# A change to a kernel

A Trainium2 kernel in Tile. Each change is traced through the code before it is run; then its result is given, and at the end why.

## The inputs

From the reference program:

~~~python
D_MODEL = 1024
BATCH = 1
SEQ = 1024
DEPTH = 1
N_HEADS = 16
HEAD_DIM = D_MODEL // N_HEADS
D_ATTN = N_HEADS * HEAD_DIM
BLOCK_Q = 128
SB_SCALE = HEAD_DIM ** -0.5
POOL_WINDOWS = (2, 4, 8, 16)
N_POOL_GROUPS = len(POOL_WINDOWS)
D_POOL = D_MODEL
POOL_GROUP_DIM = D_POOL // N_POOL_GROUPS
SPLITS = (D_ATTN, D_ATTN, D_ATTN, D_ATTN, D_POOL, D_POOL, D_MODEL, D_MODEL)
IN_COLS = sum(SPLITS)
EPS = 1e-6
kernel_name = "hybrid_stickbreak_pool_block"
_drawn_inputs = setup_inputs
def setup_inputs(seed: int = 0) -> dict:
    key = jax.random.key(seed)
    ks = jax.random.split(key, 13)
    f32 = jnp.float32
    nrm = lambda k, shape, s: jax.random.normal(k, shape, f32) * s
    return {
        "x": nrm(ks[0], (BATCH, SEQ, D_MODEL), 1.0),
        "c": nrm(ks[1], (BATCH, D_MODEL), 1.0),
        "norm_gain": 1.0 + nrm(ks[2], (DEPTH, D_MODEL), 0.05),
        "w_ada": nrm(ks[3], (DEPTH, D_MODEL, 3 * D_MODEL), 0.5 * D_MODEL ** -0.5),
        "b_ada": nrm(ks[4], (DEPTH, 3 * D_MODEL), 0.01),
        "w_in": nrm(ks[5], (DEPTH, D_MODEL, IN_COLS), D_MODEL ** -0.5),
        "pool_w": nrm(ks[6], (DEPTH, N_POOL_GROUPS, POOL_GROUP_DIM, POOL_GROUP_DIM), POOL_GROUP_DIM ** -0.5),
        "pool_scale": 1.0 + nrm(ks[7], (DEPTH, D_POOL), 0.1),
        "w_branch_a": nrm(ks[8], (DEPTH, D_ATTN, D_MODEL), D_ATTN ** -0.5),
        "w_branch_b": nrm(ks[9], (DEPTH, D_POOL, D_MODEL), D_POOL ** -0.5),
        "w_out": nrm(ks[10], (DEPTH, D_MODEL, D_MODEL), D_MODEL ** -0.5),
        "final_gain": 1.0 + nrm(ks[11], (D_MODEL,), 0.05),
    }
def setup_inputs(seed=0):
    import zlib
    import numpy as np
    out = dict(_drawn_inputs(seed))
    spreads = {}
    factors = {'norm_gain': 5.294, 'b_ada': 8.0, 'pool_scale': 5.329}
    for name, (base, spread) in spreads.items():
        noise = np.random.default_rng([zlib.crc32(name.encode()), seed]).standard_normal(out[name].shape)
        drawn = base * np.exp(spread * noise) if base else spread * noise
        out[name] = __import__('jax').numpy.asarray(drawn.astype(out[name].dtype))
    for name, factor in factors.items():
        out[name] = (out[name] * factor).astype(out[name].dtype)
    return out
~~~

## The kernel

This version passes the check below.

~~~python
from contextlib import ExitStack
import concourse.bass as bass
import concourse.tile as tile
from concourse import mybir
from concourse._compat import with_exitstack
from concourse.masks import make_identity
F32 = mybir.dt.float32
F32R = mybir.dt.float32r
AF = mybir.ActivationFunctionType
ALU = mybir.AluOpType
PSUM = bass.MemoryType.PSUM
P = 128
D = 1024
S = 1024
KB = D // P
NP = 8
QUANTA = (56, 56, 56, 56, 56, 56, 56, 52)
MA_AT = (6, 12, 18, 24, 24, 24, 24, 24)
HD = 64
EPS = 1e-6
WINDOWS = (2, 4, 8, 16)
CQ, CK, CV, CZA, CU, CZB, CMA, CMB = (8 * i for i in range(8))
@with_exitstack
def block_kernel(ctx, tc, a, out):
    nc = tc.nc
    v, act, gp = nc.vector, nc.scalar, nc.gpsimd
    def pool(name, **kw):
        return tc.tile_pool(name=name, bufs=1, reuse_waits="tile", **kw)
    const = ctx.enter_context(pool("const"))
    big = ctx.enter_context(pool("big"))
    wts = ctx.enter_context(pool("wts"))
    dram = ctx.enter_context(tc.tile_pool(name="dram", bufs=1, space=bass.MemoryType.DRAM))
    psp = ctx.enter_context(tc.tile_pool(name="psp", bufs=2, space=PSUM))
    def bank(tag, name):
        return psp.tile([P, 512], F32, tag=tag, name=name)
    ga_d = dram.tile([NP, P, 2, S], F32, name="ga_d")
    sa_d = dram.tile([KB, P, S], F32, name="sa_d")
    g_d = dram.tile([1, D], F32, name="g_d")
    v_d = dram.tile([8, P, D], F32, name="v_d")
    sb_d = dram.tile([KB, P, S], F32, name="sb_d")
    mb_d = dram.tile([KB, P, S], F32, name="mb_d")
    ident = const.tile([P, P], F32, name="ident")
    make_identity(nc, ident)
    ones = const.tile([P, P], F32, name="ones")
    gp.memset(ones, 1.0)
    mhalf = const.tile([P, 8], F32, name="mhalf")
    gp.memset(mhalf, -0.5)
    vecs = const.tile([P, 40], F32, name="vecs")
    nc.sync.dma_start(vecs, a["vecs"])
    c_v, gain_v, psc_v = vecs[:, 0:8], vecs[:, 8:16], vecs[:, 16:24]
    bada_v = vecs[:, 24:40]
    pinned = [False]
    def order(op):
        def issue(*args, **kw):
            ins = op(*args, **kw)
            if pinned[0]:
                tc.keep_in_program_order(ins)
        return issue
    mm = order(nc.tensor.matmul)
    def transpose(dst, src):
        order(nc.tensor.transpose)(dst, src, ident)
    def split(src, shape, pl, tag, bufs, hi_eng, lo_eng, name):
        hl = pl.tile([shape[0], 2] + list(shape[1:]), F32R, tag=tag, bufs=bufs, name=name)
        hi, lo = hl[:, 0], hl[:, 1]
        copy_to(hi_eng, hi, src)
        lo_eng.tensor_tensor(lo, src, hi.bitcast(F32), op=ALU.subtract)
        return hi, lo
    def copy_to(eng, dst, src):
        if eng is act:
            act.copy(dst, src)
        elif eng is gp:
            gp.tensor_scalar(dst, src, 1.0, 0.0, op0=ALU.mult, op1=ALU.add)
        else:
            v.tensor_copy(dst, src)
    def load_w(src, name, hi_eng, lo_eng):
        raw = wts.tile([P, KB, P], F32, tag="raw", bufs=2, name=name + "_raw")
        nc.sync.dma_start(raw.rearrange("p k c -> p (k c)"), src)
        return split(raw, [P, KB, P], wts, "whl", 2, hi_eng, lo_eng, name)
    def mm3(ps, whl, mhl, kbs, mov, first=True, last=True):
        (wh, wl), (mh, ml) = whl, mhl
        n = len(kbs)
        for i, kb in enumerate(kbs):
            for j, (w, m) in enumerate(((wh, mh), (wh, ml), (wl, mh))):
                mm(
                    ps, w[:, kb], mov(m, kb),
                    start=first and i == 0 and j == 0, stop=last and i == n - 1 and j == 2,
                )
    hT = big.tile([P, 2, KB, S], F32R, tag="hm", bufs=1, name="hT")
    h_hi, h_lo = hT[:, 0], hT[:, 1]
    def hmov(sh):
        return lambda m, kb: m[:, kb, sh * 512:sh * 512 + 512]
    def project(ct, name, use, he, le):
        whl = load_w(a["w_in"][ct], name, he, le)
        for sh in range(2):
            ps = bank("pj", f"{name}_{sh}")
            mm3(ps, whl, (h_hi, h_lo), range(KB), hmov(sh))
            use(sh, ps)
    def sigmoid_out(pl, bufs, dst, name):
        def use(sh, ps):
            sg = pl.tile([P, 512], F32, tag="sg", bufs=bufs, name=f"{name}_sg{sh}")
            act.activation(sg, ps, AF.Sigmoid)
            act.dma_start(dst[:, sh * 512:sh * 512 + 512], sg)
        return use
    early = ExitStack()
    first = early.enter_context(pool("first"))
    with pool("init") as init:
        sig = const.tile([P, 8], F32, name="csig")
        act.activation(sig, c_v, AF.Sigmoid)
        sc = const.tile([P, 8], F32, name="csilu")
        v.tensor_mul(sc, c_v, sig)
        affb = const.tile([P, 8], F32, name="affb")
        v.scalar_tensor_tensor(affb, bada_v[:, 8:16], 1.0, gain_v, ALU.add, ALU.mult)
        mod = [init.tile([P, 2], F32, name=f"mod{kb}") for kb in range(KB)]
        xs = [init.tile([P, D], F32, name=f"x{sb}") for sb in range(4)]
        def load(dst, src):
            tc.keep_in_program_order(nc.sync.dma_start(dst, src))
        def load_x(sb):
            if sb in (4, 6):
                pr = init.tile([P, 2, D], F32, tag="wa", bufs=3, name=f"x{sb}")
                xs.extend([pr[:, 0], pr[:, 1]])
            load(xs[sb], a["x"][sb * P:(sb + 1) * P, :])
        def norm_x(sb):
            st = init.tile([P, 4], F32, tag="st", bufs=4, name=f"st{sb}")
            junk = init.tile([P, D], F32, tag="junk", bufs=1, name=f"junk{sb}")
            act.activation(junk, xs[sb], AF.Square, accum_out=st[:, 0:1])
            gp.tensor_scalar(st[:, 1:2], st[:, 0:1], 1.0 / D, EPS, op0=ALU.mult, op1=ALU.add)
            gp.tensor_tensor(st[:, 2:3], st[:, 1:2], mhalf[:, 0:1], op=ALU.pow)
            v.tensor_scalar_mul(xs[sb], xs[sb], st[:, 2:3])
        was = {}
        def load_mod(kb, parts=1):
            was[kb] = init.tile([P, KB, 2 * P], F32, tag="wa", bufs=3, name=f"wa{kb}")
            n = KB // parts
            for i in range(parts):
                load(was[kb][:, i * n:i * n + n].rearrange("p k c -> p (k c)"), a["w_mod"][kb][:, i * n * 2 * P:(i + 1) * n * 2 * P])
        def modulation(kb):
            if kb == KB:
                return
            wa = was.pop(kb)
            nv = KB if kb < NA else 6
            acc = init.tile([P, 2 * P], F32, tag="acc", bufs=2, name=f"acc{kb}")
            v.tensor_scalar_mul(acc, wa[:, 0], sc[:, 0:1])
            for k in range(1, nv):
                v.scalar_tensor_tensor(acc, wa[:, k], sc[:, k:k + 1], acc, ALU.mult, ALU.add)
            parts = [acc]
            for k in range(nv, KB):
                acg = init.tile([P, 2 * P], F32, tag="acg", bufs=2, name=f"acg{kb}_{k}")
                gp.tensor_scalar_mul(acg, wa[:, k], sc[:, k:k + 1])
                parts.insert(0, acg)
            mps = bank("av", f"mps{kb}")
            for i in range(2):
                for k, part in enumerate(parts):
                    mm(mps[:, i:i + 1], part[:, i * P:(i + 1) * P], ones[:, 0:1], start=k == 0, stop=k == len(parts) - 1)
            order(act.activation)(mod[kb][:, 0:1], mps[:, 0:1], AF.Identity, bias=bada_v[:, kb:kb + 1])
            order(act.activation)(mod[kb][:, 1:2], mps[:, 1:2], AF.Identity, bias=affb[:, kb:kb + 1], scale=gain_v[:, kb:kb + 1])
        xts = {}
        def turn_x(sh, kb):
            pt = xts[sh, kb] = bank("tr", f"xt{sh}_{kb}")
            for i in range(4):
                transpose(pt[:, i * P:(i + 1) * P], xs[4 * sh + i][:, kb * P:(kb + 1) * P])
        def make_h(sh, kb, lo_eng):
            hf = init.tile([P, 512], F32, tag="hf", bufs=3, name=f"hf{sh}_{kb}")
            order(act.activation)(hf, xts.pop((sh, kb)), AF.Identity, bias=mod[kb][:, 0:1], scale=mod[kb][:, 1:2])
            sl = slice(sh * 512, sh * 512 + 512)
            order(act.copy)(h_hi[:, kb, sl], hf)
            lo_eng.tensor_sub(h_lo[:, kb, sl], hf, h_hi[:, kb, sl].bitcast(F32))
        NA = 6
        tags = ("pj", "pj", "z", "z", "av", "tr")
        def first_w(i):
            raw = wts.tile([P, KB, P], F32, tag="raw", bufs=2, name=f"wmb{i}_raw")
            load(raw.rearrange("p k c -> p (k c)"), a["w_in"][CMB + i])
            pl, tag, n = (first, "whl0", NA) if i < NA else (wts, "whl", 2)
            hl = pl.tile([P, 2, KB, P], F32R, tag=tag, bufs=n, name=f"wmb{i}")
            order(act.copy)(hl[:, 0], raw)
            gp.tensor_sub(hl[:, 1], raw, hl[:, 0].bitcast(F32))
            return hl[:, 0], hl[:, 1]
        use = [sigmoid_out(first, 3, sb_d[i], f"mb{i}") for i in range(KB)]
        load_mod(0, 2)
        for sb in range(4):
            load_x(sb)
            norm_x(sb)
        whl, accs = [], [bank(t, f"mba{i}") for i, t in enumerate(tags)]
        h = (h_hi, h_lo)
        pinned[0] = True
        for kb in range(KB + 1):
            kp, sl = kb - 1, slice(0, 512)
            for kind in ("wm" if kb == 0 else "mw"):
                if kind == "m" and kb + 1 < KB:
                    load_mod(kb + 1)
                if kind == "w" and kb < NA:
                    whl.append(first_w(kb))
            todo = [(i, k) for i in range(min(kb, NA)) for k in range(0 if i == kp else kp, kb)]
            for n, (i, k) in enumerate(todo):
                if n == 1:
                    modulation(kb)
                mm(accs[i], whl[i][0][:, k], h_hi[:, k, sl], start=k == 0, stop=False)
                mm(accs[i], whl[i][1][:, k], h_hi[:, k, sl], start=False, stop=False)
            if len(todo) < 2:
                modulation(kb)
            for i, k in todo:
                mm(accs[i], whl[i][0][:, k], h_lo[:, k, sl], start=False, stop=k == KB - 1)
            if kb < KB:
                if kb == 0:
                    turn_x(0, 0)
                make_h(0, kb, gp)
                if kb + 1 < KB:
                    turn_x(0, kb + 1)
        pinned[0] = False
        for i in range(NA, KB):
            whl.append(first_w(i))
        for sb in range(4, 8):
            load_x(sb)
        for i in range(NA):
            use[i](0, accs[i])
        for sb in range(4, 8):
            norm_x(sb)
        for i in range(NA, KB):
            ps = bank("pj", f"mb{i}_0")
            mm3(ps, whl[i], h, range(KB), hmov(0))
            use[i](0, ps)
        for kb in range(KB):
            turn_x(1, kb)
            make_h(1, kb, v)
    with pool("vp") as vp:
        def load_wv(hf, k2):
            raw = wts.tile([P, 2, 512], F32, tag="raw", bufs=2, name=f"wv{hf}_{k2}_raw")
            nc.sync.dma_start(raw.rearrange("p k c -> p (k c)"), a["w_v"][hf, k2])
            return split(raw, [P, 2, 512], vp, "wv", 6, act, v, f"wv{hf}_{k2}")
        wv = [[load_wv(0, k2) for k2 in range(4)]]
        for i in reversed(range(KB)):
            ps = bank("pj", f"mb{i}_1")
            mm3(ps, whl[i], h, range(KB), hmov(1))
            use[i](1, ps)
        for hf in range(2):
            if hf == 0:
                wv.append([load_wv(1, k2) for k2 in range(4)])
            for sb in range(8):
                ss = slice(sb * P, (sb + 1) * P)
                ps = bank("pj", f"v{sb}_{hf}")
                for kb in range(KB):
                    hh, hl = h_hi[:, kb, ss], h_lo[:, kb, ss]
                    wh, wl = (w[:, kb % 2] for w in wv[hf][kb // 2])
                    for n, (l, w) in enumerate(((hh, wh), (hh, wl), (hl, wh))):
                        mm(ps, l, w, start=kb == 0 and n == 0, stop=kb == KB - 1 and n == 2)
                vo = vp.tile([P, 512], F32, tag="vo", bufs=3, name=f"vo{sb}_{hf}")
                act.copy(vo, ps)
                nc.sync.dma_start(v_d[sb][:, hf * 512:hf * 512 + 512], vo)
    early.close()
    with pool("pb") as pb:
        invn = pb.tile([P, 16], F32, name="invn")
        for j in range(16):
            gp.memset(invn[:, j:j + 1], 1.0 / (16 - j))
        gb = pb.tile([P, 2, KB, S], F32R, name="gb")
        for g, win in enumerate(WINDOWS):
            dhl = []
            for cb in range(2):
                j = 2 * g + cb
                u = pb.tile([P, S + 16], F32, tag="u", bufs=2, name=f"u{j}")
                v.memset(u[:, S:], 0.0)
                project(CU + j, f"wu{j}", lambda sh, ps: act.copy(u[:, sh * 512:sh * 512 + 512], ps), v, gp)
                cur, n, step = u, S + 16, 1
                while step < win:
                    nxt = pb.tile([P, S + 16], F32, tag="win", bufs=2, name=f"win{j}_{step}")
                    n -= step
                    v.tensor_add(nxt[:, :n], cur[:, :n], cur[:, step:step + n])
                    cur, step = nxt, 2 * step
                t0 = S - win + 1
                d = pb.tile([P, S], F32, tag="win", bufs=2, name=f"d{j}")
                v.scalar_tensor_tensor(d[:, :t0], cur[:, :t0], 1.0 / win, u[:, :t0], ALU.mult, ALU.subtract)
                tl = pb.tile([P, 16], F32, tag="tl", bufs=2, name=f"tl{j}")
                v.tensor_mul(tl[:, :win - 1], cur[:, t0:S], invn[:, 16 - win + 1:])
                v.tensor_sub(d[:, t0:], tl[:, :win - 1], u[:, t0:S])
                dhl.append(split(d, [P, S], pb, "dhl", 3, v, v, f"dhl{j}"))
            praw = wts.tile([P, 2, 256], F32, tag="raw", bufs=2, name=f"praw{g}")
            nc.sync.dma_start(praw, a["pool_w"][g].rearrange("(k p) d -> p k d", p=P))
            ph, pl_ = split(praw, [P, 2, 256], pb, "phl", 1, v, v, f"phl{g}")
            for ob in range(2):
                j = 2 * g + ob
                zs = [pb.tile([P, 512], F32, tag="zs", bufs=3, name=f"zs{j}_{sh}") for sh in range(2)]
                def silu(sh, ps):
                    act.activation(zs[sh], ps, AF.Sigmoid)
                    v.tensor_mul(zs[sh], ps, zs[sh])
                project(CZB + j, f"wzb{j}", silu, v, gp)
                for sh in range(2):
                    sl = slice(sh * 512, sh * 512 + 512)
                    ps = bank("tr", f"pool{j}_{sh}")
                    for cb in range(2):
                        (dh, dl) = dhl[cb]
                        oc = slice(ob * P, ob * P + P)
                        for i, (w, m) in enumerate(((ph, dh), (ph, dl), (pl_, dh))):
                            mm(ps, w[:, cb, oc], m[:, sl], start=cb == 0 and i == 0, stop=cb == 1 and i == 2)
                    z = zs[sh]
                    v.scalar_tensor_tensor(z, ps, psc_v[:, j:j + 1], z, ALU.mult, ALU.mult)
                    act.copy(gb[:, 0, j, sl], z)
                    v.tensor_sub(gb[:, 1, j, sl], z, gb[:, 0, j, sl].bitcast(F32))
        gacc, bg = (pb.tile([P, S + 16], F32, tag="u", bufs=2, name=n)[:, :D] for n in ("gacc", "bg"))
        nc.sync.dma_start(bg, a["b_gate"].broadcast_to([P, D]))
        for j in range(KB):
            sm = [pb.tile([P, 512], F32, tag="zs", bufs=3, name=f"sm{j}_{sh}") for sh in range(2)]
            for sh in range(2):
                nc.sync.dma_start(sm[sh], sb_d[j][:, sh * 512:sh * 512 + 512])
            whl = load_w(a["w_branch_b"][j], f"wb{j}", v, gp)
            wg = wts.tile([P, D], F32, tag="raw", bufs=2, name=f"wg{j}")
            nc.sync.dma_start(wg, a["w_gate"][j * P:(j + 1) * P, :])
            if j == 0:
                v.tensor_scalar_mul(gacc, wg, sc[:, 0:1])
            else:
                v.scalar_tensor_tensor(gacc, wg, sc[:, j:j + 1], gacc, ALU.mult, ALU.add)
            for sh in range(2):
                ps = bank("pj", f"pb{j}_{sh}")
                mm3(ps, whl, (gb[:, 0], gb[:, 1]), range(KB), hmov(sh))
                v.tensor_mul(sm[sh], ps, sm[sh])
                nc.sync.dma_start(mb_d[j][:, sh * 512:sh * 512 + 512], sm[sh])
        for hf in range(2):
            sl = slice(hf * 512, hf * 512 + 512)
            ps = bank("z", f"gate{hf}")
            mm(ps, ones, gacc[:, sl], start=True, stop=True)
            v.tensor_add(bg[:, sl], ps, bg[:, sl])
        nc.sync.dma_start(g_d, bg[0:1, :])
    with pool("at") as at:
        pair = {}
        def pair_tiles(p):
            pair[p] = dict(
                q=[at.tile([P, S], F32R, tag=f"q{h}", bufs=2, name=f"q{p}_{h}") for h in range(2)],
                kh=at.tile([P, 2, S], F32R, tag="kh", bufs=2, name=f"kh{p}"),
                kl=at.tile([P, S], F32R, tag="kl", bufs=2, name=f"kl{p}"),
                vv=at.tile([P, 8, 2, 2, HD], F32R, tag="vv", bufs=2, name=f"vv{p}"),
                za=at.tile([P, S], F32, tag="za", bufs=2, name=f"za{p}"),
            )
            return pair[p]
        def half(h):
            return slice(64 * h, 64 * h + 64)
        def use_q(p, sh, ps):
            qs, sl = pair[p]["q"], slice(sh * 512, sh * 512 + 512)
            for h in range(2):
                r, o = half(h), half(1 - h)
                act.copy(qs[h][r, sl], ps[r])
                v.tensor_sub(qs[h][o, sl], ps[r], qs[h][r, sl].bitcast(F32))
        def use_k(p, sh, ps):
            kh, kl, sl = pair[p]["kh"], pair[p]["kl"], slice(sh * 512, sh * 512 + 512)
            for h in range(2):
                r, o = half(h), half(1 - h)
                act.copy(kh[r, h, sl], ps[r])
                v.tensor_sub(kl[r, sl], ps[r], kh[r, h, sl].bitcast(F32))
                nc.sync.dma_start(kh[o, h, sl].bitcast(F32), kh[r, h, sl].bitcast(F32))
        def load_v(p):
            vr = wts.tile([P, 8, 2, HD], F32, tag="raw", bufs=2, name=f"vr{p}")
            nc.sync.dma_start(vr.rearrange("p b h d -> p b (h d)"), v_d[:, :, p * P:(p + 1) * P].rearrange("b p c -> p b c"))
            hi, lo = (pair[p]["vv"][:, :, :, i, :] for i in range(2))
            act.copy(hi, vr)
            gp.tensor_sub(lo, vr, hi.bitcast(F32))
        def use_za(p, sh, ps):
            z = pair[p]["za"][:, sh * 512:sh * 512 + 512]
            act.activation(z, ps, AF.Sigmoid)
            v.tensor_mul(z, ps, z)
        def projections():
            todo = []
            for p in range(NP):
                todo += [(CQ + p, p, use_q), (CK + p, p, use_k), (CZA + p, p, use_za)]
            at_ = MA_AT
            for j in range(KB):
                todo.insert(at_[j] + j, (CMA + j, j, None))
            ws = {}
            def load(i):
                if i < len(todo) and i not in ws:
                    ct = todo[i][0]
                    ws[i] = load_w(a["w_in"][ct], f"w{ct}", v, gp)
            for i, (ct, p, use) in enumerate(todo):
                load(i)
                load(i + 1)
                if use is use_q:
                    pair_tiles(p)
                if use is use_za:
                    load_v(p)
                if use is None:
                    out_ = sigmoid_out(wts, 1, sa_d[p], f"ma{p}")
                for sh in range(2):
                    ps = bank("pj", f"p{ct}_{sh}")
                    for kb in range(KB):
                        wh, wl = ws[i]
                        for n, (w, m) in enumerate(((wh, h_hi), (wh, h_lo), (wl, h_hi))):
                            mm(ps, w[:, kb], m[:, kb, sh * 512:sh * 512 + 512], start=kb == 0 and n == 0, stop=kb == KB - 1 and n == 2)
                        if kb < KB - 1:
                            yield (ct, sh, kb)
                    if use is None:
                        out_(sh, ps)
                    else:
                        use(p, sh, ps)
                    yield (ct, sh, KB - 1)
                del ws[i]
        unit_rows = {}
        def z_items(u):
            p, h, t = u
            st = pair[p]
            r = half(h)
            rows = unit_rows[u] = []
            for qb in (2 * t, 2 * t + 1):
                n0 = qb * P
                W = S - n0
                om = at.tile([P, S], F32, tag="om", bufs=2, name=f"om{p}_{h}_{qb}")
                be = at.tile([P, S], F32, tag="be", bufs=6, name=f"be{p}_{h}_{qb}")
                nch = (W + 511) // 512
                b0 = 0
                for i in range(nch):
                    n = -(-((W - b0) // P) // (nch - i)) * P
                    zp = bank("z", f"z{p}_{h}_{qb}_{i}")
                    ks, qsl = slice(n0 + b0, n0 + b0 + n), slice(n0, n0 + P)
                    mm(zp[:, :n], st["q"][h][:, qsl], st["kh"][:, h, ks], start=True, stop=False)
                    mm(zp[:, :n], st["q"][h][r, qsl], st["kl"][r, ks], start=False, stop=True)
                    act.activation(om[:, b0:b0 + n], zp[:, :n], AF.Sigmoid, scale=-0.125)
                    act.activation(be[:, b0:b0 + n], zp[:, :n], AF.Sigmoid, scale=0.125)
                    b0 += n
                    if i == 0:
                        for tl, fill in ((om, 1.0), (be, 0.0)):
                            gp.affine_select(out=tl[:, :P], in_=tl[:, :P], pattern=[[1, P]], compare_op=ALU.is_gt, fill=fill, base=0, channel_multiplier=-1)
                    if i == nch - 1:
                        v.tensor_tensor_scan(om[:, :W], om[:, :W], om[:, :W], 1.0, ALU.mult, ALU.min)
                        v.tensor_mul(be[:, 1:W], be[:, 1:W], om[:, :W - 1])
                        rows.append(be)
                    yield
        def av_items(u):
            p, h, t = u
            st, rows, r = pair[p], unit_rows.pop(u), half(h)
            vv, za = st["vv"], st["za"]
            k0 = 2 * t
            av = bank("av", f"av{p}_{h}_{t}").rearrange("p (a q) -> p a q", a=2)
            def turn(kp):
                pt = bank("tr", f"wt{p}_{h}_{t}_{kp}")
                blocks, off = [], 0
                for kb in (2 * kp, 2 * kp + 1):
                    qn = min(2, kb - k0 + 1)
                    for i in range(qn):
                        col = (kb - k0 - i) * P
                        transpose(pt[:, off + i * P:off + (i + 1) * P], rows[i][:, col:col + P])
                    blocks.append((kb, off, qn * P))
                    off += qn * P
                wt = at.tile([P, 2, 512], F32R, tag="wt", bufs=3, name=f"wt{p}_{h}_{t}_{kp}")
                act.copy(wt[:, 0, :off], pt[:, :off])
                v.tensor_sub(wt[:, 1, :off], pt[:, :off], wt[:, 0, :off].bitcast(F32))
                return wt, blocks if kp > t else blocks[::-1]
            def product(wt, blocks, first, last):
                for j, (kb, o, n) in enumerate(blocks):
                    mm(av[:, :, :n], vv[:, kb, h].rearrange("p a d -> p (a d)"), wt[:, :, o:o + n],
                       start=first and j == 0, stop=last and j == 1)
            waiting, done = [], 0
            for kp in range(t, 4):
                waiting.append(turn(kp))
                yield
                if len(waiting) == 2:
                    product(*waiting.pop(0), done == 0, False)
                    done += 1
                    yield
            product(*waiting[0], done == 0, True)
            sl = slice(t * 256, t * 256 + 256)
            tp = at.tile([P, 2, 256], F32, tag="tp", bufs=2, name=f"tp{p}_{h}_{t}")
            act.copy(tp[r, 0], av[64:128, 0])
            act.copy(tp[r, 1], av[0:64, 1])
            v.tensor_add(tp[r, 0], av[0:64, 0], tp[r, 0])
            gp.tensor_add(tp[r, 0], tp[r, 0], tp[r, 1])
            gp.tensor_mul(tp[r, 0], tp[r, 0], za[r, sl])
            gs = at.tile([P, 2, 256], F32R, tag="gs", bufs=2, name=f"gs{p}_{h}_{t}")
            act.copy(gs[r, 0], tp[r, 0])
            v.tensor_sub(gs[r, 1], tp[r, 0], gs[r, 0].bitcast(F32))
            nc.sync.dma_start(ga_d[p][r, :, sl], gs[r].bitcast(F32))
            if (h, t) == (1, 3):
                del pair[p]
            yield
        units = [(p, h, t) for p in range(NP) for h in range(2) for t in range(4)]
        proj = projections()
        def fill(n):
            for _ in range(n):
                if next(proj, None) is None:
                    return
        def n_z(u):
            return 4 if u[2] < 2 else 2
        def n_av(u):
            return 2 * (4 - u[2])
        def step(zu, au, quanta):
            gens = [(g, n) for g, n in ((zu and (z_items(zu), n_z(zu))) or (None, 0), (au and (av_items(au), n_av(au))) or (None, 0)) if n]
            order = sorted((((i + 0.5) / n, k) for k, (g, n) in enumerate(gens) for i in range(n)))
            done = 0
            for i, (_, k) in enumerate(order):
                next(gens[k][0])
                upto = quanta * (i + 1) // len(order)
                fill(upto - done)
                done = upto
            for g, _ in gens:
                assert next(g, None) is None
        fill(32)
        pinned[0] = True
        step(units[0], None, 8)
        step(units[1], None, 8)
        share = {0: 28, 1: 14, 2: 18, 3: 12}
        for p in range(NP):
            acc_, used, tot = 0, 0, QUANTA[p]
            for h in range(2):
                for t in range(4):
                    i = p * 8 + h * 4 + t
                    acc_ += share[t]
                    upto = tot * acc_ // 144
                    step(units[i + 2] if i + 2 < len(units) else None, units[i], upto - used)
                    used = upto
        pinned[0] = False
    with pool("fin") as fin:
        NK = 20
        def k4(shape, name, dt=F32):
            return fin.tile(shape, dt, tag="k4", bufs=NK, name=name)
        def load_ga(sh):
            ga = []
            for p in range(NP):
                g_ = k4([P, 2, 512], f"ga{sh}_{p}", F32R)
                nc.sync.dma_start(g_.bitcast(F32), ga_d[p][:, :, sh * 512:sh * 512 + 512])
                ga.append(g_)
            return ga
        def load_wo(kb):
            wr = fin.tile([P, D], F32, tag="wor", bufs=2, name=f"wor{kb}")
            nc.sync.dma_start(wr, a["w_out"][kb * P:(kb + 1) * P, :])
            act.copy(wo[:, 0, kb], wr)
            gp.tensor_sub(wo[:, 1, kb], wr, wo[:, 0, kb].bitcast(F32))
        ga = load_ga(0)
        fill(10000)
        bg = fin.tile([P, D], F32, name="bg")
        nc.sync.dma_start(bg, g_d.broadcast_to([P, D]))
        fg = fin.tile([P, D], F32, name="fg")
        nc.sync.dma_start(fg, a["final_gain"].broadcast_to([P, D]))
        wo = big.tile([P, 2, KB, D], F32R, tag="hm", bufs=1, name="wo")
        for sh in range(2):
            sl = slice(sh * 512, sh * 512 + 512)
            ms = []
            for j in range(KB):
                whl = load_w(a["w_branch_a"][j], f"wa{sh}_{j}", act, v)
                s_ = fin.tile([P, 512], F32, tag="s_", bufs=2, name=f"s{sh}_{j}")
                nc.sync.dma_start(s_, sa_d[j][:, sl])
                m_ = fin.tile([P, 512], F32, tag="m_", bufs=2, name=f"m{sh}_{j}")
                nc.sync.dma_start(m_, mb_d[j][:, sl])
                ps = bank("pj", f"pa{sh}_{j}")
                n = 0
                for p in range(NP):
                    for w, m in ((whl[0], ga[p][:, 0]), (whl[0], ga[p][:, 1]), (whl[1], ga[p][:, 0])):
                        mm(ps, w[:, p], m, start=n == 0, stop=n == 23)
                        n += 1
                v.tensor_mul(s_, ps, s_)
                v.tensor_add(m_, m_, s_)
                ms.append(split(m_, [P, 512], fin, "k4", NK, v, v, f"mhl{sh}_{j}"))
                if sh == 0:
                    load_wo(j)
            if sh == 0:
                ga = load_ga(1)
            for i in range(4):
                sb = 4 * sh + i
                ss = slice(i * P, (i + 1) * P)
                y = fin.tile([P, D], F32, tag="y", bufs=2, name=f"y{sb}")
                nc.sync.dma_start(y, a["x"][sb * P:(sb + 1) * P, :])
                q = fin.tile([P, 8], F32, tag="qq", bufs=2, name=f"qq{sb}")
                for hf in range(2):
                    cl = slice(hf * 512, hf * 512 + 512)
                    ps = bank(("z", "av", "tr")[(2 * sb + hf) % 3], f"o{sb}_{hf}")
                    n = 0
                    for kb in range(KB):
                        mh, ml = ms[kb][0][:, ss], ms[kb][1][:, ss]
                        for l, w in ((mh, wo[:, 0, kb, cl]), (mh, wo[:, 1, kb, cl]), (ml, wo[:, 0, kb, cl])):
                            mm(ps, l, w, start=n == 0, stop=n == 23)
                            n += 1
                    t_ = fin.tile([P, 512], F32, tag="t_", bufs=2, name=f"t{sb}_{hf}")
                    v.tensor_mul(t_, ps, bg[:, cl])
                    v.tensor_add(y[:, cl], y[:, cl], t_)
                    act.activation(t_, y[:, cl], AF.Square, accum_out=q[:, hf:hf + 1])
                    if hf == 0:
                        gp.tensor_scalar(q[:, 2:3], q[:, 0:1], 1.0 / D, EPS, op0=ALU.mult, op1=ALU.add)
                v.scalar_tensor_tensor(q[:, 3:4], q[:, 1:2], 1.0 / D, q[:, 2:3], ALU.mult, ALU.add)
                gp.tensor_tensor(q[:, 4:5], q[:, 3:4], mhalf[:, 0:1], op=ALU.pow)
                for hf in range(2):
                    cl = slice(hf * 512, hf * 512 + 512)
                    v.scalar_tensor_tensor(y[:, cl], y[:, cl], q[:, 4:5], fg[:, cl], ALU.mult, ALU.mult)
                    nc.sync.dma_start(out[sb * P:(sb + 1) * P, cl], y[:, cl])
def kernel(x, c, norm_gain, w_ada, b_ada, w_in, pool_w, pool_scale,
           w_branch_a, w_branch_b, w_out, final_gain):
    import numpy as np
    import concourse.bacc as bacc
    from concourse.bass_utils import run_bass_kernel_spmd
    def cols(t):
        return np.asarray(t).reshape(-1, P).T
    def col_tiles(w):
        w = np.asarray(w)
        k, n = w.shape
        t = w.reshape(k // P, P, n // P, P).transpose(2, 1, 0, 3)
        return np.ascontiguousarray(t).reshape(n // P, P, k)
    b = np.asarray(b_ada)[0]
    wm = np.asarray(w_ada)[0]
    w_mod = wm[:, :2 * D].reshape(KB, P, 2, KB, P).transpose(3, 1, 0, 2, 4)
    b_mod = cols(b[:2 * D])
    w_v = np.asarray(w_in)[0][:, 2 * D:3 * D].reshape(4, 2, P, 2, 512).transpose(3, 0, 2, 1, 4)
    arrays = {
        "x": np.ascontiguousarray(np.asarray(x)[0, ::-1]),
        "vecs": np.ascontiguousarray(np.concatenate(
            [cols(np.asarray(c)[0]), cols(np.asarray(norm_gain)[0]), cols(np.asarray(pool_scale)[0]), b_mod], axis=1)),
        "b_gate": np.ascontiguousarray(b[2 * D:][None]),
        "final_gain": np.ascontiguousarray(np.asarray(final_gain)[None]),
        "w_mod": np.ascontiguousarray(w_mod).reshape(KB, P, 2 * D),
        "w_gate": np.ascontiguousarray(wm[:, 2 * D:]),
        "w_in": col_tiles(np.asarray(w_in)[0]),
        "w_v": np.ascontiguousarray(w_v).reshape(2, 4, P, D),
        "pool_w": np.ascontiguousarray(np.asarray(pool_w)[0]),
        "w_branch_a": col_tiles(np.asarray(w_branch_a)[0]),
        "w_branch_b": col_tiles(np.asarray(w_branch_b)[0]),
        "w_out": np.ascontiguousarray(np.asarray(w_out)[0]),
    }
    nc = bacc.Bacc("TRN2", target_bir_lowering=False, num_devices=1, dynamic_dma_scratch_size=2048)
    aps = {k: nc.dram_tensor(f"in_{k}", t.shape, F32, kind="ExternalInput").ap() for k, t in arrays.items()}
    out = nc.dram_tensor("out_y", (S, D), F32, kind="ExternalOutput").ap()
    with tile.TileContext(nc, schedule_with_timeline_sim=True) as tc:
        block_kernel(tc, aps, out)
    r = run_bass_kernel_spmd(nc, [{f"in_{k}": t for k, t in arrays.items()}], core_ids=[0])
    y = np.asarray(r.results[0]["out_y"])
    return np.ascontiguousarray(y[::-1])[None]
~~~

## The check

Each version is built for the chip and then run in the instruction-level simulator with its race detector on. The run must end, and the outputs must be finite and agree with the reference within bounds. A version can fail by a data race, a semaphore race, a deadlock, NaN or inf, wrong values, a read of memory that it has not written, or a refusal by the build. The simulator fills memory that was never written with NaN and refuses most reads of bytes that still belong to an earlier tile. Tile gives a tile its slot at its first write; tiles of one tag take their slots in the order in which the code first writes them, while other ready work may be reordered; a deadlock over slots is found when the kernel is built.

## Change 1, to the kernel above

~~~diff
--- before.py
+++ after.py
@@ -15,7 +15,13 @@
 KB = D // P
 NP = 8
 QUANTA = (56, 56, 56, 56, 56, 56, 56, 52)
-MA_AT = (6, 12, 18, 24, 24, 24, 24, 24)
+MA_HALVES = 7
+MOVED = (0, 1)
+T_ORDER = (0, 2, 1, 3)
+LEAD = {0: 4, 1: 4, 2: 2, 3: 2}
+NBE = (3, 4)
+SHARE = (18, 18, 18, 18)
+SKEW = 2
 HD = 64
 EPS = 1e-6
 WINDOWS = (2, 4, 8, 16)
@@ -354,17 +360,21 @@
             v.tensor_mul(z, ps, z)
         def projections():
             todo = []
+            halves = [(CMA + j, j, None, (sh,)) for j in range(MA_HALVES // 2 + 1) for sh in range(2)]
             for p in range(NP):
-                todo += [(CQ + p, p, use_q), (CK + p, p, use_k), (CZA + p, p, use_za)]
-            at_ = MA_AT
-            for j in range(KB):
-                todo.insert(at_[j] + j, (CMA + j, j, None))
+                todo += [(CQ + p, p, use_q, (0, 1)), (CK + p, p, use_k, (0, 1))]
+                if 0 < p <= MA_HALVES:
+                    todo.append(halves[p - 1])
+                todo.append((CZA + p, p, use_za, (0, 1)))
+            if MA_HALVES % 2:
+                todo.append(halves[MA_HALVES])
+            todo += [(CMA + j, j, None, (0, 1)) for j in range((MA_HALVES + 1) // 2, KB)]
             ws = {}
             def load(i):
                 if i < len(todo) and i not in ws:
                     ct = todo[i][0]
-                    ws[i] = load_w(a["w_in"][ct], f"w{ct}", v, gp)
-            for i, (ct, p, use) in enumerate(todo):
+                    ws[i] = load_w(a["w_in"][ct], f"w{ct}_{i}", v, gp)
+            for i, (ct, p, use, shs) in enumerate(todo):
                 load(i)
                 load(i + 1)
                 if use is use_q:
@@ -372,8 +382,8 @@
                 if use is use_za:
                     load_v(p)
                 if use is None:
-                    out_ = sigmoid_out(wts, 1, sa_d[p], f"ma{p}")
-                for sh in range(2):
+                    out_ = sigmoid_out(wts, 1, sa_d[p], f"ma{p}_{shs[0]}")
+                for sh in shs:
                     ps = bank("pj", f"p{ct}_{sh}")
                     for kb in range(KB):
                         wh, wl = ws[i]
@@ -393,11 +403,17 @@
             st = pair[p]
             r = half(h)
             rows = unit_rows[u] = []
+            if t in MOVED:
+                nr = 32 * (15 - 4 * t)
+                turned = at.tile([P, 4, 480], F32, tag="turned", bufs=1, name=f"turned{p}_{h}_{t}")
             for qb in (2 * t, 2 * t + 1):
                 n0 = qb * P
                 W = S - n0
                 om = at.tile([P, S], F32, tag="om", bufs=2, name=f"om{p}_{h}_{qb}")
-                be = at.tile([P, S], F32, tag="be", bufs=6, name=f"be{p}_{h}_{qb}")
+                if t in MOVED:
+                    be = at.tile([P, S], F32, tag="be", bufs=NBE[0], name=f"be{p}_{h}_{qb}")
+                else:
+                    be = at.tile([P, S - 256 * min(set(range(4)) - set(MOVED))], F32, tag="be_", bufs=NBE[1], name=f"be{p}_{h}_{qb}")
                 nch = (W + 511) // 512
                 b0 = 0
                 for i in range(nch):
@@ -415,15 +431,36 @@
                     if i == nch - 1:
                         v.tensor_tensor_scan(om[:, :W], om[:, :W], om[:, :W], 1.0, ALU.mult, ALU.min)
                         v.tensor_mul(be[:, 1:W], be[:, 1:W], om[:, :W - 1])
-                        rows.append(be)
+                        if t in MOVED:
+                            b1 = qb - 2 * t
+                            dst = turned[:, :, :nr].rearrange("p j (b c) -> p b j c", c=32)[:, b1::2]
+                            v.transpose(dst, be[:, :W].rearrange("p (b j c) -> p b j c", j=4, c=32))
+                        else:
+                            rows.append(be)
                     yield
+            if t in MOVED:
+                wm = at.tile([P, 4, 480], F32, tag="moved", bufs=2, name=f"moved{p}_{h}_{t}")
+                for i in range(4):
+                    for j in range(4):
+                        nc.sync.dma_start(wm[32 * j:32 * j + 32, i, :nr], turned[32 * i:32 * i + 32, j, :nr])
+                rows.append(wm)
         def av_items(u):
             p, h, t = u
             st, rows, r = pair[p], unit_rows.pop(u), half(h)
             vv, za = st["vv"], st["za"]
             k0 = 2 * t
             av = bank("av", f"av{p}_{h}_{t}").rearrange("p (a q) -> p a q", a=2)
+            def take(kp):
+                off, n = (0, 96) if kp == t else (96 + 128 * (kp - t - 1), 128)
+                wm = rows[0]
+                wt = at.tile([P, 2, 4, 128], F32R, tag="wt", bufs=2, name=f"wt{p}_{h}_{t}_{kp}")
+                act.copy(wt[:, 0, :, :n], wm[:, :, off:off + n])
+                lo_eng = gp if (kp - t) % 2 == 0 else v
+                lo_eng.tensor_sub(wt[:, 1, :, :n], wm[:, :, off:off + n], wt[:, 0, :, :n].bitcast(F32))
+                return wt, [(k0 + 1, 32, 64), (k0, 0, 32)] if kp == t else [(2 * kp, 0, 64), (2 * kp + 1, 64, 64)]
             def turn(kp):
+                if t in MOVED:
+                    return take(kp)
                 pt = bank("tr", f"wt{p}_{h}_{t}_{kp}")
                 blocks, off = [], 0
                 for kb in (2 * kp, 2 * kp + 1):
@@ -433,12 +470,16 @@
                         transpose(pt[:, off + i * P:off + (i + 1) * P], rows[i][:, col:col + P])
                     blocks.append((kb, off, qn * P))
                     off += qn * P
-                wt = at.tile([P, 2, 512], F32R, tag="wt", bufs=3, name=f"wt{p}_{h}_{t}_{kp}")
+                wt = at.tile([P, 2, 512], F32R, tag="wt", bufs=2, name=f"wt{p}_{h}_{t}_{kp}")
                 act.copy(wt[:, 0, :off], pt[:, :off])
                 v.tensor_sub(wt[:, 1, :off], pt[:, :off], wt[:, 0, :off].bitcast(F32))
                 return wt, blocks if kp > t else blocks[::-1]
             def product(wt, blocks, first, last):
                 for j, (kb, o, n) in enumerate(blocks):
+                    if t in MOVED:
+                        mm(av.rearrange("p a (i c) -> p a i c", i=4)[:, :, :, 64 - n:], vv[:, kb, h].rearrange("p a d -> p (a d)"), wt[:, :, :, o:o + n],
+                           start=first and j == 0, stop=last and j == 1)
+                        continue
                     mm(av[:, :, :n], vv[:, kb, h].rearrange("p a d -> p (a d)"), wt[:, :, o:o + n],
                        start=first and j == 0, stop=last and j == 1)
             waiting, done = [], 0
@@ -452,9 +493,18 @@
             product(*waiting[0], done == 0, True)
             sl = slice(t * 256, t * 256 + 256)
             tp = at.tile([P, 2, 256], F32, tag="tp", bufs=2, name=f"tp{p}_{h}_{t}")
-            act.copy(tp[r, 0], av[64:128, 0])
-            act.copy(tp[r, 1], av[0:64, 1])
-            v.tensor_add(tp[r, 0], av[0:64, 0], tp[r, 0])
+            def q_order(x):
+                if t in MOVED:
+                    return [x.rearrange("p (i b c) -> p b i c", i=4, b=2)[:, 1 - b] for b in range(2)]
+                return [x]
+            def to(x):
+                return [x[:, b * P:b * P + P].rearrange("p (i c) -> p i c", i=4) for b in range(2)] if t in MOVED else [x]
+            for d_, s_ in zip(to(tp[r, 0]), q_order(av[64:128, 0])):
+                act.copy(d_, s_)
+            for d_, s_ in zip(to(tp[r, 1]), q_order(av[0:64, 1])):
+                act.copy(d_, s_)
+            for d_, s_ in zip(to(tp[r, 0]), q_order(av[0:64, 0])):
+                v.tensor_add(d_, s_, d_)
             gp.tensor_add(tp[r, 0], tp[r, 0], tp[r, 1])
             gp.tensor_mul(tp[r, 0], tp[r, 0], za[r, sl])
             gs = at.tile([P, 2, 256], F32R, tag="gs", bufs=2, name=f"gs{p}_{h}_{t}")
@@ -464,7 +514,10 @@
             if (h, t) == (1, 3):
                 del pair[p]
             yield
-        units = [(p, h, t) for p in range(NP) for h in range(2) for t in range(4)]
+        units = [(p, h, t) for p in range(NP) for h in range(2) for t in T_ORDER]
+        ahead = {}
+        for i, u in enumerate(units):
+            ahead.setdefault(i - LEAD[u[2]], []).append(u)
         proj = projections()
         def fill(n):
             for _ in range(n):
@@ -474,9 +527,11 @@
             return 4 if u[2] < 2 else 2
         def n_av(u):
             return 2 * (4 - u[2])
-        def step(zu, au, quanta):
-            gens = [(g, n) for g, n in ((zu and (z_items(zu), n_z(zu))) or (None, 0), (au and (av_items(au), n_av(au))) or (None, 0)) if n]
-            order = sorted((((i + 0.5) / n, k) for k, (g, n) in enumerate(gens) for i in range(n)))
+        def step(zus, au, quanta):
+            gens = [(z_items(zu), n_z(zu)) for zu in zus]
+            if au:
+                gens.append((av_items(au), n_av(au)))
+            order = sorted(((i + 0.5) / n, k) for k, (g, n) in enumerate(gens) for i in range(n))
             done = 0
             for i, (_, k) in enumerate(order):
                 next(gens[k][0])
@@ -487,17 +542,18 @@
                 assert next(g, None) is None
         fill(32)
         pinned[0] = True
-        step(units[0], None, 8)
-        step(units[1], None, 8)
-        share = {0: 28, 1: 14, 2: 18, 3: 12}
+        early_ = sorted(s_ for s_ in ahead if s_ < 0)
+        for n, s_ in enumerate(early_):
+            step(ahead[s_], None, 16 * (n + 1) // len(early_) - 16 * n // len(early_))
+        tot_share = 2 * sum(SHARE)
         for p in range(NP):
             acc_, used, tot = 0, 0, QUANTA[p]
             for h in range(2):
                 for t in range(4):
                     i = p * 8 + h * 4 + t
-                    acc_ += share[t]
-                    upto = tot * acc_ // 144
-                    step(units[i + 2] if i + 2 < len(units) else None, units[i], upto - used)
+                    acc_ += SHARE[t] + (SKEW if h == 0 else -SKEW)
+                    upto = tot * acc_ // tot_share
+                    step(ahead.get(i, []), units[i], upto - used)
                     used = upto
         pinned[0] = False
     with pool("fin") as fin:
~~~

### Trace

1. The hunks in order.
- Constants replace `MA_AT`.
- `projections` splits MA tiles j=0..3 into single `sh` halves. It touches tags `raw`, `whl`, `sg`, bank `pj` and `sa_d`.
- `z_items` gains tags `turned` (1 slot), `moved` (2) and `be_` (4). `be` drops from 6 slots to 3. It adds a Vector `transpose` and 16 DMAs per moved unit.
- `av_items` gains `take`. `wt` drops from 3 slots to 2, `product` writes strided columns of the `av` bank, and the evacuation goes through `q_order`/`to`.
- `units` follows `T_ORDER`, and `ahead` uses `LEAD`.
- `step` takes a list, and the early steps and shares change.

2. Is the projection list complete? `halves` has j=0..3 times sh=0,1, which is 8 entries. p=1..7 take `halves[0..6]`, `halves[7]` is appended, then j=4..7 are full. Quanta are 8·48 + 8·8 + 4·16 = 512, as before. Filled: 32 + 16 + 7·56 + 52 = 492, and `fill(10000)` does 20 more. Every half of `sa_d` is written once before `fin` reads it. `ws` is keyed by i, and the names carry i or `shs[0]`, so repeated tiles do not collide.

3. Which step runs which z? Unit positions mod 4 are t=0,2,1,3.
- Index 0 goes to step -4, index 2 to -2, index 1 to -1. Index 4 goes to 0, 3 to 1, 6 to 2, 5 to 3, 8 to 4 and 7 to 5.
- The early steps are [-4,-2,-1] with quanta 5, 5 and 6, which is 16. This finishes ZA0 before av(0).
- Each step holds one z unit, so two `turned` tiles are never open at once.

4. Does z(1,0,0), now at step 4, precede its Q1 and K1? Before step 4, acc_ is 4·20 = 80 and 56·80//144 = 31 quanta, while Q1 plus K1 is 32. The missing quantum is K1, sh=1, kb=7.
- Step 4 has 8 av and 4 z items and 37-31 = 6 quanta.
- The order is av (fill 0), then z item 0. That item has n = 512 and reads keys 0..511 and queries 0..127, all sh=0 and written.
- Then `upto` = 6·2//12 = 1, which runs the missing quantum and `use_k`.
- z item 1 reads keys 512..1023 afterwards.

The margin is exactly one item, yet the write precedes the read in code order. The same numbers repeat for p=1..6.

5. Pair slots: 144 shares are used by the end of each p (80+64). The first call for Q(p+2) therefore comes in step 8(p+1), after av of unit 8p+7. Tags of 2 slots suffice. `del pair[p]` fires at (1,3), still last in `T_ORDER`.

6. Slot cycles.
- `be_`: at step 1 indices 1 and 3 hold 2+2 = 4. At step 3 index 1 has been consumed, and index 5 takes its two.
- `moved`: index 4 is the third tile, and its DMAs are issued when the generator is exhausted in the `assert next(g, None)` loop. All `take` reads of index 0 were issued in that step's main loop, so the slot's releasers come first in code.
- `turned`: the next `v.transpose` waits on DMAs that wait on their own unit's transposes and on earlier takes.
- `wt`: two turns, then `product` pops one before the next turn. At t=3 there is one.

Every wait points backwards, so no cycle appears.

7. Block counts for the transpose. At t=0 nr = 480, or 15 blocks. qb=0 has W=1024 and 8 blocks against `[0::2]` of 15 = 8. qb=1 has 7 against `[1::2]` = 7. At t=1 nr = 352, or 11: 6 and 5 against W=768 and 640. `turned[:, :, :nr]` is therefore fully written before the DMAs.

8. Contents. The Trainium skill's Vector engine page says the DVE transpose turns each 32×32 block independently rather than a whole 128×128.
- After it, turned[32i+r, j, 32b+c] = be[32i+c, 128·bsrc+32j+r], with b = 2·bsrc+b1.
- The DMA puts this at wm[32j+r, i, 32b+c]. The partition is now the key within its block, and the query is 32i+c.
- Partitions step only in dim 0 of both DMA patterns, as the SBUF and DMA pages of the Trainium skill require.

9. Column order in `take`. Key block k0 with qb0 is b=0. Block k0+m has qb1 at b=2m-1 and qb0 at b=2m.
- For kp==t, `(k0 + 1, 32, 64)` is b=1,2 and `(k0, 0, 32)` is b=0.
- For kp=t+1, off=96 is b=3, which is m=2, i.e. 2kp.
- The last trip at t=0, kp=3 ends at 96+256+128 = 480. At t=1 it ends at 352.

Nothing past nr is read, and with n=96 the products read no column of `wt` past 96.

10. Accumulation: the starting product has n=64 and covers all 2·4·64 = 512 columns. The n=32 product then adds at `64 - n:` = 32..63, qb0's place. `stop` falls at kp=3, j=1. One bank and one group are involved. Output [P,2,4,n] matches the moving [P,2,4,n].

11. Evacuation: `q_order` splits 256 as i=4, b=2, c=32 and picks `1 - b`, so qb0 reads the second 32 of each i. `to` writes query 32i+c in block b, and both sides are [64,4,32]. `gs` and `ga_d` then see natural order. The add has one PSUM input.

12. Operands: `gp` subtracts SBUF only, and `act` and `v` read PSUM in fp32. `v.transpose` has SBUF fp32 input and output, with three free dims on the destination ([64,8],[480,4],[1,32]). The Trainium skill does not say whether that builder form accepts three free dims, which leaves a residual doubt. `be_` is [P,512], and W at t=2 is 512 and 384.

13. Space in `at`: q 16384, kh 16384, kl 8192, vv 16384, za 8192, om 8192, be 12288, be_ 8192, turned 7680, moved 15360, wt 8192, tp 4096, gs 4096. The sum is 133632. Adding `hm` 65536 and `wts` 26624 (raw 8192, whl 16384, sg 2048) gives 225792. `const` is 512+512+32+160+96 = 1312, for a total of 227104. Trn2 has 229376, and `dynamic_dma_scratch_size=2048`, read as bytes per partition, leaves 227328. It fits, with at most 224 bytes to spare. Any further reservation by the builder is not in the printed lines.

14. Engine hand-offs: transposes, DMAs and takes are all on pool tiles, so Tile orders them. No crossbar transpose is used, as the DMAs are plain copies.

15. Weighing. No wrong index, early read or slot cycle was found. The riskiest new access is z item 0 of (p+1,0,0) at step 4, closed by `ks` lying in sh=0 and by `fill(upto - done)` before item 1. The remaining risk is a build refusal, through the margin of at most 224 bytes or the transpose pattern. The forecast is a pass.

Verdict before the run: it passes the check (chance of passing: 76 in 100).

### Result

The version passed the check.

## Why change 1 passed

A near version read memory that it had not written, or went out of bounds:

~~~text
RuntimeError: Attempt to read data for sbuf tensor kh2_4517 (id: 439) accessed memory that's potentially conflicting with
  - kh0_3255 (line 330, id: 302)
~~~

From that version to this one:

~~~diff
--- before.py
+++ after.py
@@ -16,5 +16,5 @@
 NP = 8
 QUANTA = (56, 56, 56, 56, 56, 56, 56, 52)
-MA_AT = (6, 12, 18, 24, 24, 24, 24, 24)
+MA_HALVES = 7
 MOVED = (0, 1)
 T_ORDER = (0, 2, 1, 3)
@@ -361,15 +361,19 @@
         def projections():
             todo = []
+            halves = [(CMA + j, j, None, (sh,)) for j in range(MA_HALVES // 2 + 1) for sh in range(2)]
             for p in range(NP):
-                todo += [(CQ + p, p, use_q), (CK + p, p, use_k), (CZA + p, p, use_za)]
-            at_ = MA_AT
-            for j in range(KB):
-                todo.insert(at_[j] + j, (CMA + j, j, None))
+                todo += [(CQ + p, p, use_q, (0, 1)), (CK + p, p, use_k, (0, 1))]
+                if 0 < p <= MA_HALVES:
+                    todo.append(halves[p - 1])
+                todo.append((CZA + p, p, use_za, (0, 1)))
+            if MA_HALVES % 2:
+                todo.append(halves[MA_HALVES])
+            todo += [(CMA + j, j, None, (0, 1)) for j in range((MA_HALVES + 1) // 2, KB)]
             ws = {}
             def load(i):
                 if i < len(todo) and i not in ws:
                     ct = todo[i][0]
-                    ws[i] = load_w(a["w_in"][ct], f"w{ct}", v, gp)
-            for i, (ct, p, use) in enumerate(todo):
+                    ws[i] = load_w(a["w_in"][ct], f"w{ct}_{i}", v, gp)
+            for i, (ct, p, use, shs) in enumerate(todo):
                 load(i)
                 load(i + 1)
@@ -379,6 +383,6 @@
                     load_v(p)
                 if use is None:
-                    out_ = sigmoid_out(wts, 1, sa_d[p], f"ma{p}")
-                for sh in range(2):
+                    out_ = sigmoid_out(wts, 1, sa_d[p], f"ma{p}_{shs[0]}")
+                for sh in shs:
                     ps = bank("pj", f"p{ct}_{sh}")
                     for kb in range(KB):
~~~

The tightest place is the key reads of `(p+1,0,0)`, which `LEAD` puts at step 8p+4.

In the passing version `todo.append(halves[p - 1])` adds only 8 quanta per pair, so K(p+1) ends at quantum 48+56p+32 = 80+56p. Before step 8p+4, 48+56p+31 = 79+56p have run. z item 0 reads only sh=0 columns, already written, and the fill after it runs the last K quantum before item 1 reads columns 512 on.

The near version used `todo.insert(at_[j] + j, (CMA + j, j, None))` with `MA_AT` starting at 6, which puts a whole 16-quantum MA tile ahead of Q2. K2 then ends at 96+16+32 = 144, and even its sh=0 half ends at 136. Step 12 opens with 135 done, so item 0 reads `kh2` before `use_k` has written any of it. Its slot was last held by `kh0`, the two names in the message; that item 0 is the read is likely, since the message names only the tiles.

The rule comes from the code and the message: the writes of the columns that a read takes from a tile must be issued ahead of that read. Tile orders the accesses it is given and cannot supply a write issued later.

The trace in hindsight. The forecast was right. Step 4 decided it: 31 quanta against 32, one item of margin, and the same margin at p=1 (135 against 136), where the near version broke.

Step 3 is false in "Each step holds one z unit": steps 60, 62 and 63 hold none, since units 64, 66 and 65 do not exist. Its use, that two `turned` tiles are never open together, stands.

The space sum recounts to 227104 bytes, 224 under the trace's limit. The pass settles both doubts of step 12 and step 13 for this build: the three-free-dim `v.transpose` was accepted and the tiles fit. The limit itself rested on a guess about what the builder reserves. Behaviour on a chip was not run.

To carry over. When work is moved in a hand-paced generator that feeds tiles to a consumer started several steps ahead, count the quanta issued before each first read for every pair, not just the first: here pair 1 survives under both orders and pair 2 does not.
